# A change to a kernel

A Trainium2 kernel in Tile. Each change is traced through the code before it is run; then its result is given, and at the end why.

## The inputs

From the reference program:

~~~python
D_MODEL = 1024
BATCH = 1
SEQ = 2048
DEPTH = 1
DEC_BATCH = 1
DEC_SEQ = 32
PAST_LEN = 128
CHUNK = 64
HEAD_DIM = 64
N_HEADS_A = 4
N_HEADS_B = 8
WIDTH_A = N_HEADS_A * 2 * HEAD_DIM
WIDTH_B = N_HEADS_B * HEAD_DIM
MIX_WIDTH = WIDTH_A + WIDTH_B
IN_COLS = 3 * WIDTH_A + 3 * WIDTH_B
D_FF = 4 * D_MODEL
D_PLE = 256
N_BUCKETS = 32
MAX_DISTANCE = 128
BAND_CHUNKS = 8
WINDOW_B = BAND_CHUNKS * CHUNK
BAND_LEN = WINDOW_B + CHUNK
REL_CLIP = 128
Q_BLOCK = 128
EPS = 1e-6
SUBLN_EPS = 1e-5
NEG = -1e30
kernel_name = "hymba_diff_band_stream_step"
_drawn_inputs = setup_inputs
def setup_inputs(seed: int = 0) -> dict:
    key = jax.random.key(seed)
    ks = jax.random.split(key, 32)
    f32 = jnp.float32
    nrm = lambda k, shape, s: jax.random.normal(k, shape, f32) * s
    cache_b_len = min(WINDOW_B, PAST_LEN)
    return {
        "x_prompt": nrm(ks[0], (BATCH, SEQ, D_MODEL), 1.0),
        "x_sample": nrm(ks[1], (DEC_BATCH, DEC_SEQ, D_MODEL), 1.0),
        "cache_a_k": nrm(ks[2], (DEPTH, DEC_BATCH, PAST_LEN, N_HEADS_A, 2, HEAD_DIM), 1.0),
        "cache_a_v": nrm(ks[3], (DEPTH, DEC_BATCH, PAST_LEN, N_HEADS_A, 2 * HEAD_DIM), 1.0),
        "cache_b_k": nrm(ks[4], (DEPTH, DEC_BATCH, cache_b_len, N_HEADS_B, HEAD_DIM), 1.0),
        "cache_b_v": nrm(ks[5], (DEPTH, DEC_BATCH, cache_b_len, N_HEADS_B, HEAD_DIM), 1.0),
        "p_prompt": nrm(ks[6], (DEPTH, BATCH, SEQ, D_PLE), 1.0),
        "p_sample": nrm(ks[7], (DEPTH, DEC_BATCH, DEC_SEQ, D_PLE), 1.0),
        "t5_table": nrm(ks[8], (N_BUCKETS, N_HEADS_A), 0.5),
        "g_attn": 1.0 + nrm(ks[9], (DEPTH, D_MODEL), 0.02),
        "w_in": nrm(ks[10], (DEPTH, D_MODEL, IN_COLS), D_MODEL ** -0.5),
        "lambda_q1": nrm(ks[11], (DEPTH, HEAD_DIM), 0.1),
        "lambda_k1": nrm(ks[12], (DEPTH, HEAD_DIM), 0.1),
        "lambda_q2": nrm(ks[13], (DEPTH, HEAD_DIM), 0.1),
        "lambda_k2": nrm(ks[14], (DEPTH, HEAD_DIM), 0.1),
        "subln_g": 1.0 + nrm(ks[15], (DEPTH, 2 * HEAD_DIM), 0.02),
        "band_table": nrm(ks[16], (DEPTH, 2 * REL_CLIP + 1, N_HEADS_B), 0.5),
        "out_norm_b": 1.0 + nrm(ks[17], (DEPTH, WIDTH_B), 0.02),
        "w_out": nrm(ks[18], (DEPTH, MIX_WIDTH, D_MODEL), MIX_WIDTH ** -0.5),
        "g_mlp": 1.0 + nrm(ks[19], (DEPTH, D_MODEL), 0.02),
        "w_up": nrm(ks[20], (DEPTH, D_MODEL, D_FF), D_MODEL ** -0.5),
        "w_down": nrm(ks[21], (DEPTH, D_FF, D_MODEL), D_FF ** -0.5),
        "w_ple_gate": nrm(ks[22], (DEPTH, D_MODEL, D_MODEL), D_MODEL ** -0.5),
        "w_ple_proj": nrm(ks[23], (DEPTH, D_PLE, D_MODEL), D_PLE ** -0.5),
        "g_final": 1.0 + nrm(ks[24], (D_MODEL,), 0.02),
    }
def setup_inputs(seed=0):
    import zlib
    import numpy as np
    out = dict(_drawn_inputs(seed))
    spreads = {}
    factors = {'lambda_k2': 3.428,
     'subln_g': 6.488,
     'out_norm_b': 5.487,
     'g_mlp': 3.777,
     'g_final': 2.847}
    for name, (base, spread) in spreads.items():
        noise = np.random.default_rng([zlib.crc32(name.encode()), seed]).standard_normal(out[name].shape)
        drawn = base * np.exp(spread * noise) if base else spread * noise
        out[name] = __import__('jax').numpy.asarray(drawn.astype(out[name].dtype))
    for name, factor in factors.items():
        out[name] = (out[name] * factor).astype(out[name].dtype)
    return out
~~~

## The kernel

This version passes the check below. Parts that the changes do not touch are left out, as marked.

~~~python
import math
from contextlib import ExitStack
import numpy as np
import concourse.bacc as bacc
import concourse.bass as bass
import concourse.tile as tile
from concourse import mybir
from concourse.bass_utils import run_bass_kernel_spmd
from concourse.masks import make_identity
F32 = mybir.dt.float32
F32R = mybir.dt.float32r
AF = mybir.ActivationFunctionType
ALU = mybir.AluOpType
AX = mybir.AxisListType
PSUM = bass.MemoryType.PSUM
P = 128
D = 1024
SP = 2048
SS = 32
T = SP + SS
# ... lines 21 to 24 left out
DPLE = 256
# ... lines 26 to 29 left out
BLK = 544
SUBS = {
# ... lines 32 to 36 left out
BN = {0: 512, 1: 512, 2: 512, 3: 544}
HALVES = [(0, 1), (2, 3)]
def toks(b):
    out = []
    for i in range(4):
        out.append((i * P, P))
    if b == 3:
        out.append((512, SS))
# ... lines 45 to 49 left out
def onehots():
    oa = np.zeros((32, 384), np.float32)
    for d in range(383):
        oa[t5_bucket(d - 255), d] = 1.0
    ob = np.zeros((P, 2, 768), np.float32)
    for d in range(767):
        i = max(d - 639, -128) + 128
# ... lines 57 to 65 stand in the diff
    def __init__(self, tc, a):
        self.tc = tc
        self.nc = tc.nc
        self.a = a
    def dma(self, dst, src):
        if dst.dtype == F32R:
            dst = dst.bitcast(F32)
        if src.dtype == F32R:
            src = src.bitcast(F32)
        self.nc.sync.dma_start(dst, src)
    def split(self, hi, lo, raw, hi_eng="act", lo_eng="pool"):
        nc = self.nc
        if hi_eng == "act":
            nc.scalar.activation(hi, raw, AF.Copy)
        else:
            nc.vector.tensor_copy(hi, raw)
        eng = nc.gpsimd if lo_eng == "pool" else nc.vector
        eng.tensor_tensor(lo, raw, hi.bitcast(F32), op=ALU.subtract)
    def wunit(self, src, shape, hi_eng="act", lo_eng="pool"):
        nc = self.nc
        raw = self.wp.tile([P] + shape, F32, tag="wr", bufs=2, name="wr")
        self.dma(raw, src)
        hi = self.wp.tile([P] + shape, F32R, tag="wh", bufs=3, name="wh")
        lo = self.wp.tile([P] + shape, F32R, tag="wl", bufs=3, name="wl")
        self.split(hi, lo, raw, hi_eng, lo_eng)
        return hi, lo
    def mm3(self, ps, terms, start=True, stop=True):
        nc = self.nc
        n = len(terms)
        for i, (lh, ll, rh, rl) in enumerate(terms):
# ... lines 96 to 98 left out
    def rsqrt(self, pool, src, n, scale, eps, eng, tag="rs", np_=P):
        nc = self.nc
        v = pool.tile([P, n], F32, tag=tag + "v", name="rsv")[:np_]
        nc.scalar.activation(v, src, AF.Copy, scale=scale, bias=eps)
        y0 = pool.tile([P, n], F32, tag=tag + "y", name="rsy")[:np_]
        nc.scalar.activation(y0, v, AF.Ln)
        nc.scalar.activation(y0, y0, AF.Exp, scale=-0.5)
# ... lines 106 to 129 left out
        self.g_b = cols("g_b_s", a["out_norm_b"][0], 4)
        self.g_sub = cols("g_sub_s", a["subln_g"][0], 1)
        nc.vector.tensor_scalar(self.g_sub, self.g_sub, 1.0 - LAM_INIT, None, op0=ALU.mult)
    def lam(self, cp, wk):
        nc, a = self.nc, self.a
        lv = wk.tile([P, 4, HD], F32, name="lv")
        for i, n in enumerate(("lambda_q1", "lambda_k1", "lambda_q2", "lambda_k2")):
            self.dma(lv[:, i], a[n].broadcast_to([P, HD]))
        pr = wk.tile([P, 2, HD], F32, name="lpr")
        nc.vector.tensor_tensor(pr[:, 0], lv[:, 0], lv[:, 1], op=ALU.mult)
        nc.vector.tensor_tensor(pr[:, 1], lv[:, 2], lv[:, 3], op=ALU.mult)
        s = wk.tile([P, 2], F32, name="lsum")
        nc.vector.tensor_reduce(s, pr, axis=AX.X, op=ALU.add)
# ... lines 143 to 146 left out
        nc.vector.tensor_scalar(self.nlam, self.nlam, -LAM_INIT, None, op0=ALU.add)
    def biases(self, wk, ps):
        nc, a = self.nc, self.a
        oa = wk.tile([32, 384], F32, name="oa")
        self.dma(oa, a["onehot_a"])
        ob = wk.tile([P, 2, 768], F32, name="ob")
        self.dma(ob, a["onehot_b"])
        ta = wk.tile([32, 4], F32, name="ta")
# ... lines 155 to 168 stand in the diff
        self.dba = self.dram([4, P * 384], F32, "dba")
        self.dbb = self.dram([8, P * 768], F32, "dbb")
        self.dma(
            self.dba.rearrange("h (r c) -> h r c", c=384), va.unsqueeze(1).broadcast_to([4, P, 384])
        )
        self.dma(
            self.dbb.rearrange("h (r c) -> h r c", c=768), vb.unsqueeze(1).broadcast_to([8, P, 768])
        )
    def dram(self, shape, dt, name):
        return self.dp.tile(shape, dt, name=name)
# ... lines 179 to 193 left out
    def scratch(self):
        self.xT = self.dram([P, 8, T], F32, "xT")
        self.qS = self.dram([8, 2, P, T], F32, "qS")
        self.kS = self.dram([8, 2, P, KC], F32, "kS")
        self.vS = [self.dram([KC, D], F32, "vSa"), self.dram([KC, D], F32, "vSb")]
# ... lines 199 to 209 stand in the diff
            self.dma(x[:n], self.xsrc(t0, n))
            a32 = pp.tile([P, 8, P], F32, tag="a32", name="a32")
            st = pp.tile([P, 1], F32, tag="st", name="st")
            nc.scalar.activation(
# ... lines 214 to 226 stand in the diff
                nc.scalar.activation(xt[:, 4 * h : 4 * h + 4, :n], xp[:, :, :n], AF.Copy)
                for k in range(4):
                    kk = 4 * h + k
                    nc.vector.scalar_tensor_tensor(
                        a32[:, kk, :n], xp[:, k, :n], self.g_attn[:, kk : kk + 1], rb[:, :n],
                        op0=ALU.mult, op1=ALU.mult,
# ... lines 233 to 239 stand in the diff
        return [(0, 512 * b, 512), (512, SP + PAST, SS)]
    def proj(self, half, grp, acts, sg, mm, tp):
        nc, a = self.nc, self.a
        W = a["w_in"][0]
        base = 1536 * grp
# ... lines 245 to 248 left out
        for c in range(2):
            col = base + 1024 + 256 * c
            wv = W[:, col : col + 256].rearrange("(k p) c -> p k c", p=P)
            u = [self.wunit(wv[:, 4 * i : 4 * i + 4], [4, 256]) for i in range(2)]
            for b in half:
                aH, aL = acts[b]
                for c0, n in toks(b):
                    t0 = 512 * b + c0
                    ps = mm.tile([P, 512], F32, tag="mm", name="vps")
                    self.mm3(
                        ps[:n, :256],
                        [
                            (aH[:, k, c0 : c0 + n], aL[:, k, c0 : c0 + n], u[k // 4][0][:, k % 4], u[k // 4][1][:, k % 4])
# ... lines 262 to 264 left out
                    raw = sg.tile([P, 256], F32, tag="vraw", bufs=2, name="vraw")
                    nc.scalar.activation(raw[:n], ps[:n, :256], AF.Copy)
                    hl = sg.tile([P, hc, 2, dv], F32R, tag="vhl", bufs=2, name="vhl")
                    r3 = raw.rearrange("p (h d) -> p h d", d=dv)
                    self.split(hl[:n, :, 0], hl[:n, :, 1], r3[:n], "dve", "pool")
                    row = t0 if t0 < SP else t0 + PAST
# ... lines 271 to 274 left out
                    if t0 >= SP:
                        self.dma(vo_s[0:n, 256 * c : 256 * c + 256], raw[:n])
                    elif grp == 0:
                        self.dma(vo_p[t0 : t0 + n, 256 * c : 256 * c + 256], raw[:n])
                    elif t0 >= SP - 512:
# ... lines 280 to 285 stand in the diff
                col = base + 512 * kind + P * g
                wh, wl = self.wunit(W[:, col : col + P].rearrange("(k p) c -> p k c", p=P), [8, P])
                for b in half:
                    aH, aL = acts[b]
                    hi = sg.tile([P, BLK], F32R, tag="qh", bufs=2, name="qh")
                    lo = sg.tile([P, BLK], F32R, tag="ql", bufs=2, name="ql")
                    if kind == 1:
                        raw = sg.tile([P, BLK], F32, tag="kr", bufs=2, name="kr")
                    for s0, n in SUBS[b]:
                        ps = mm.tile([P, 512], F32, tag="mm", name="qps")
                        self.mm3(
                            ps[:, :n],
                            [
                                (wh[:, k], wl[:, k], aH[:, k, s0 : s0 + n], aL[:, k, s0 : s0 + n])
# ... lines 300 to 302 left out
                        h_, l_ = hi[:, s0 : s0 + n], lo[:, s0 : s0 + n]
                        if kind == 0:
                            nc.scalar.activation(h_, ps[:, :n], AF.Copy, scale=0.125)
                            nc.vector.scalar_tensor_tensor(
                                l_, ps[:, :n], 0.125, h_.bitcast(F32), op0=ALU.mult, op1=ALU.subtract
                            )
                        else:
                            r_ = raw[:, s0 : s0 + n]
                            nc.scalar.activation(r_, ps[:, :n], AF.Copy)
                            self.split(h_, l_, r_, "dve", "pool")
                    if kind == 0:
                        for i, t in enumerate((hi, lo)):
                            self.dma(self.qS[gi, i, :, 512 * b : 512 * b + BN[b]], t[:, : BN[b]])
                        continue
# ... lines 317 to 322 stand in the diff
                            nc.tensor.transpose(tps[:, i], raw[:, i * P : i * P + P], self.ident)
                        kn = sg.tile([P, 4, P], F32, tag="kn", bufs=2, name="kn")
                        nc.scalar.activation(kn, tps, AF.Copy)
                        t0 = 512 * b if grp == 0 else 0
                        self.dma(
                            ko_p[t0 : t0 + 512, P * g : P * g + P].rearrange("(i p) c -> p i c", p=P), kn
                        )
                    if b == 3:
                        tps = tp.tile([P, 4, P], F32, tag="mm", name="ktp2")
                        nc.tensor.transpose(tps[:SS, 0], raw[:, 512:544], self.ident)
                        kn = sg.tile([P, 4, P], F32, tag="kn", bufs=2, name="kn2")
                        nc.scalar.activation(kn[:SS, 0], tps[:SS, 0], AF.Copy)
                        self.dma(ko_s[:, P * g : P * g + P], kn[:SS, 0])
    def caches(self, sg, tp):
        nc, a = self.nc, self.a
        for grp in range(2):
            nh, dv = (4, 128) if grp == 0 else (8, 64)
            ck = a["cache_a_k"] if grp == 0 else a["cache_b_k"]
            cv = a["cache_a_v"] if grp == 0 else a["cache_b_v"]
            kn = sg.tile([P, 512], F32, tag="kn", bufs=2, name="ckn")
            self.dma(kn, ck)
            tps = tp.tile([P, 4, P], F32, tag="mm", name="ctp")
            for g in range(4):
                nc.tensor.transpose(tps[:, g], kn[:, P * g : P * g + P], self.ident)
            hi = sg.tile([P, BLK], F32R, tag="qh", bufs=2, name="ckh")[:, :512]
            lo = sg.tile([P, BLK], F32R, tag="ql", bufs=2, name="ckl")[:, :512]
            tf = tps.rearrange("p a b -> p (a b)")
            nc.scalar.activation(hi, tf, AF.Copy)
            nc.vector.tensor_tensor(lo, tf, hi.bitcast(F32), op=ALU.subtract)
            for i, t in enumerate((hi, lo)):
                for g in range(4):
                    self.dma(
                        self.kS[4 * grp + g, i, :, SP : SP + PAST], t[:, P * g : P * g + P]
                    )
            for c in range(2):
                raw = sg.tile([P, 256], F32, tag="vraw", bufs=2, name="cvr")
                self.dma(raw, cv[:, 256 * c : 256 * c + 256])
                hl = sg.tile([P, nh // 2, 2, dv], F32R, tag="vhl", bufs=2, name="cvhl")
                r3 = raw.rearrange("p (h d) -> p h d", d=dv)
                self.split(hl[:, :, 0], hl[:, :, 1], r3, "dve", "pool")
                self.dma(
                    self.vS[grp][SP : SP + PAST, 512 * c : 512 * c + 512],
                    hl.rearrange("p a b d -> p (a b d)"),
                )
# ... lines 367 to 392 left out
    def attn_a_pair(self, g, j, kt, ba, pool, ps_s, ps_t, ps_o):
        nc = self.nc
        samp = j is None
        if samp:
            tiles = [None]
            t0, nq = SP, SS
        else:
            tiles = [2 * j, 2 * j + 1]
            t0, nq = 256 * j, 256
        q = self.load_q(pool, g, t0, nq, (0, 1))
        ws = []
        for qi, t in enumerate(tiles):
# ... lines 405 to 409 left out
            else:
# ... lines 411 to 416 left out
                pos = 0
                for i in range(nb):
                    n = P * ((nfar // P - pos // P + nb - i - 1) // (nb - i))
                    blocks.append((pos, n, None))
                    pos += n
# ... lines 422 to 428 stand in the diff
            z = pool.tile([P, 2, 8], F32, tag="z", bufs=2, name="z")
            for bi, (k0, n, near) in enumerate(blocks):
                for m in range(2):
                    s = ps_s.tile([P, 512], F32, tag="s", name="s")[:nr, :n]
                    for hl in range(2):
# ... lines 434 to 436 left out
                    dst = e[m][:nr, k0 - kb : k0 - kb + n]
                    nmx = nm[:nr, m, bi : bi + 1]
                    if near is None:
                        nc.vector.tensor_reduce(nmx, s, axis=AX.X, op=ALU.max, negate=True)
                        src = s
                    else:
                        nc.vector.tensor_tensor_reduce(
                            dst, s, ba[:nr, near : near + n], 1.0, -3e38, ALU.add, ALU.max, nmx
                        )
                        nc.vector.tensor_scalar(nmx, nmx, -1.0, None, op0=ALU.mult)
                        src = dst
# ... lines 448 to 481 left out
        for c0 in range(0, len(kts), 4):
# ... lines 483 to 498 left out
            for qi, w in enumerate(ws):
# ... lines 500 to 503 left out
                tp = ps_t.tile([P, 4, P], F32, tag="tp", name="tpp")
# ... lines 505 to 524 left out
        sq = pool.tile([P, 256], F32, tag="sq", bufs=1, name="sq")[:, :nq]
        nc.gpsimd.tensor_tensor(sq, os_, os_, op=ALU.mult)
# ... lines 527 to 529 left out
        ss = ps_o.tile([P, 256], F32, tag="o", name="ss")[:, :nq]
        nc.tensor.matmul(ss, self.ones, sh, start=True, stop=False)
        nc.tensor.matmul(ss, self.ones, sl_, start=False, stop=True)
# ... lines 533 to 557 left out
    def attn_b_pair(self, h, j, kt, v, kb, bb, pool, ps_s, ps_t, ps_o):
# ... lines 559 to 561 left out
        if samp:
            tiles, t0, nq = [None], SP, SS
        else:
            tiles, t0, nq = [2 * j, 2 * j + 1], 256 * j, 256
# ... lines 566 to 570 left out
        for qi, t in enumerate(tiles):
# ... lines 572 to 586 left out
            st = pool.tile([P, 5], F32, tag="st", bufs=3, name="stb")[:nr]
# ... lines 588 to 603 left out
            for x0 in range(0, len(kts), 4):
                ch = kts[x0 : x0 + 4]
                tp = ps_t.tile([P, 4, P], F32, tag="tp", name="tpb")
# ... lines 607 to 622 left out
        else:
            s0 = [i for i, _ in spans[0]]
            s1 = [i for i, _ in spans[1]]
            both = [i for i in s0 if i in s1]
            order = [(i, P, 0, 256) for i in both]
            order += [(i, P, 0, 128) for i in s0 if i not in s1]
            order += [(i, P, 128, 256) for i in s1 if i not in s0]
# ... lines 630 to 632 left out
                nc.tensor.matmul(
                    o[:, qa:qb], vt, pt[:kn, i - kfirst, qa:qb],
                    start=x == 0 and y == 0, stop=x == len(order) - 1 and y == 1,
                )
        t1 = pool.tile([64, 256], F32, tag="t1", bufs=2, name="t1")[:, :nq]
# ... lines 638 to 649 stand in the diff
            for k in range(2):
                hi = sg.tile([P, BLK], F32R, tag="qh", bufs=2, name="pph")
# ... lines 652 to 658 stand in the diff
                            tp[:, P * i : P * i + m], pn[:m, c0 // P + i, P * k : P * k + P], self.ident[:m, :m]
                        )
                    nc.scalar.activation(hi[:, c0 : c0 + w], tp[:, :w], AF.Copy)
                    nc.vector.tensor_tensor(
                        lo[:, c0 : c0 + w], tp[:, :w], hi[:, c0 : c0 + w].bitcast(F32), op=ALU.subtract
# ... lines 664 to 745 stand in the diff
            y = r[:, s0 : s0 + sn]
            nc.scalar.activation(v, ss, AF.Copy, scale=scale, bias=EPS)
            nc.scalar.activation(y, v, AF.Ln)
            nc.scalar.activation(y, y, AF.Exp, scale=-0.5)
            nc.vector.tensor_tensor(v, v, y, op=ALU.mult)
# ... lines 751 to 757 stand in the diff
        us = {}
        for f in range(nf):
            ft = nf * ch + f
            wh, wl = self.wunit(Wu[:, P * ft : P * ft + P].rearrange("(k p) c -> p k c", p=P), [8, P])
            for b in blocks:
                h, cH, cL = st[b]
                uh = up.tile([P, up.aw], F32R, tag="u", name="uh")
                ul = up.tile([P, up.aw], F32R, tag="u", name="ul")
                us[f, b] = (uh, ul)
                for s0, sn in SUBS[b]:
                    ps = mm.tile([P, 512], F32, tag="mm", name="ups")[:, :sn]
                    self.mm3(
# ... lines 770 to 779 stand in the diff
        Wd = self.a["w_down"][0]
        nd = 8 // nf
        for dh in range(nf):
            wh, wl = self.wunit(
                Wd[P * nf * ch : P * nf * (ch + 1), P * nd * dh : P * nd * (dh + 1)].rearrange(
# ... lines 785 to 788 left out
            for d in range(nd):
                dd = nd * dh + d
                for b in blocks:
                    h = st[b][0]
                    for s0, sn in SUBS[b]:
                        ps = mm.tile([P, 512], F32, tag="mm", name="dps")[:, :sn]
                        self.mm3(
                            ps,
                            [
                                (
                                    wh[:, f, P * d : P * d + P],
                                    wl[:, f, P * d : P * d + P],
                                    us[f, b][0][:, s0 : s0 + sn],
                                    us[f, b][1][:, s0 : s0 + sn],
# ... lines 803 to 806 left out
                        hv = h[:, dd, s0 : s0 + sn]
                        nc.vector.tensor_tensor(hv, hv, ps, op=ALU.add)
    def mlp(self, blocks, st, wk, up, mm, md):
        nf = 2
# ... lines 811 to 824 stand in the diff
            for k in range(2):
                self.dma(pT[i][k][:, :n], self.pS[:, i, k, t0 : t0 + n])
        hH = act.tile([P, 8, act.aw], F32R, tag="act", name="hH")
        hL = act.tile([P, 8, act.aw], F32R, tag="act", name="hL")
        for k in range(8):
            self.split(hH[:, k, :n], hL[:, k, :n], h[:, k, :n], "act", "dve" if k % 2 else "pool")
        for dq in range(2):
# ... lines 832 to 834 left out
            for d4 in range(4):
                d = 4 * dq + d4
                wh, wl = self.wunit(Wg[:, P * d : P * d + P].rearrange("(k p) c -> p k c", p=P), [8, P])
                for s0, sn in SUBS[b]:
                    pg = md.tile([P, 512], F32, tag="mm", name="gps")[:, :sn]
                    self.mm3(
                        pg,
                        [(wh[:, k], wl[:, k], hH[:, k, s0 : s0 + sn], hL[:, k, s0 : s0 + sn]) for k in range(8)],
                    )
                    sg = up.tile([P, BLK], F32, tag="u", name="sig")[:, :sn]
                    nc.scalar.activation(sg, pg, AF.Abs)
                    nc.scalar.activation(sg, sg, AF.Exp, scale=-1.0)
                    nc.scalar.activation(sg, sg, AF.Ln, bias=1.0)
                    nc.vector.scalar_tensor_tensor(sg, pg, 0.0, sg, op0=ALU.min, op1=ALU.subtract)
                    nc.scalar.activation(sg, sg, AF.Exp)
                    pq = md.tile([P, 512], F32, tag="mm", name="pps")[:, :sn]
                    self.mm3(
                        pq,
                        [
                            (
                                ph[:, k, P * d4 : P * d4 + P],
                                pl[:, k, P * d4 : P * d4 + P],
                                pT[0][k][:, s0 : s0 + sn],
                                pT[1][k][:, s0 : s0 + sn],
                            )
                            for k in range(2)
                        ],
                    )
# ... lines 863 to 868 stand in the diff
            yns = []
            for q in range(2):
                yp = mm.tile([P, 512], F32, tag="mm", name="yp")
                for k in range(4):
                    nc.tensor.transpose(yp[:tn, P * k : P * k + P], h[:, 4 * q + k, c0 : c0 + tn], self.ident)
                yn = up.tile([P, BLK], F32, tag="u", name="yn")[:, :512]
                yns.append(yn)
                nc.vector.tensor_copy(yn[:tn], yp[:tn])
                junk = up.tile([P, BLK], F32, tag="u", name="junk")[:tn, :512]
                nc.scalar.activation(junk, yp[:tn], AF.Square, accum_out=st[:tn, q : q + 1])
            nc.vector.tensor_tensor(st[:tn, 0:1], st[:tn, 0:1], st[:tn, 1:2], op=ALU.add)
            r = self.rsqrt(fk, st[:tn, 0:1], 1, 1.0 / D, EPS, nc.vector, "rf", tn)
            dst = a["y_prompt"][0, tt : tt + tn] if tt < SP else a["y_sample"][0, tt - SP : tt - SP + tn]
            for q, yn in enumerate(yns):
                nc.vector.scalar_tensor_tensor(
# ... lines 884 to 889 stand in the diff
            def opened(stack, name, bufs, space=None, side="left"):
                kw = {} if space is None else {"space": space}
                return stack.enter_context(
                    tc.tile_pool(name=name, bufs=bufs, side=side, reuse_waits="tile", **kw)
                )
            nc.scalar.preload_act_table_set("natural_log_exp_and_others")
            cp = opened(top, "cp", 1)
            self.dp = opened(top, "dp", 1, bass.MemoryType.DRAM)
            self.wp = opened(top, "wp", 3)
            mm = opened(top, "mm", MM, PSUM)
            tp = mm
            psx = ExitStack()
            ps_s = opened(psx, "pss", 5 - MM, PSUM, "right")
            ps_t = opened(psx, "pst", 2, PSUM, "right")
            ps_o = opened(psx, "pso", 1, PSUM, "right")
            self.scratch()
            s12 = ExitStack()
            self.act = opened(s12, "act", 4)
            sg = opened(s12, "sg", 2)
# ... lines 909 to 935 stand in the diff
                self.attn_a(1, opened(x, "a1", 1, side="right"), ps_s, ps_t, ps_o)
# ... lines 937 to 977 stand in the diff
    "ka_p": (SP, 512),
    "va_p": (SP, 512),
    "kb_p": (512, 512),
    "vb_p": (512, 512),
# ... lines 982 to 1012 left out
~~~

## The check

Each version is built for the chip and then run in the instruction-level simulator with its race detector on. The run must end, and the outputs must be finite and agree with the reference within bounds. A version can fail by a data race, a semaphore race, a deadlock, NaN or inf, wrong values, a read of memory that it has not written, or a refusal by the build. The simulator fills memory that was never written with NaN and refuses most reads of bytes that still belong to an earlier tile. Tile gives a tile its slot at its first write; tiles of one tag take their slots in the order in which the code first writes them, while other ready work may be reordered; a deadlock over slots is found when the kernel is built.

## Change 1, to the kernel above

~~~diff
--- before.py
+++ after.py
@@ -57,9 +57,23 @@
         ob[i % P, i // P, d] = 1.0
     return oa, ob
 MM = 2
+def drain(gen):
+    for _ in gen:
+        pass
+def weave(main, side, step, i=0):
+    for _ in main:
+        if i % step == 0:
+            next(side, None)
+        i += 1
+    drain(side)
+class Lean:
+    def __init__(self, pool, cap):
+        self.pool, self.cap = pool, cap
+    def tile(self, *args, bufs=1, **kw):
+        return self.pool.tile(*args, bufs=max(bufs - self.cap, 1), **kw)
 class Sized:
-    def __init__(self, pool, aw):
-        self.pool, self.aw = pool, aw
+    def __init__(self, pool, aw, whole=False):
+        self.pool, self.aw, self.whole = pool, aw, whole
     def tile(self, *args, **kw):
         return self.pool.tile(*args, **kw)
 class Kern:
@@ -155,14 +169,14 @@
         self.dma(ta, a["t5_table"])
         tb = wk.tile([P, 2, 8], F32, name="tb")
         self.dma(tb, a["band_table"][0, 0:256].rearrange("(c p) h -> p c h", p=P))
-        pa = ps.tile([P, 512], F32, tag="mm", name="pa")
+        pa = ps.tile([P, 512], F32, tag="tp", name="pa")
         nc.tensor.matmul(pa[:4, :384], ta, oa, start=True, stop=True)
         va = wk.tile([4, 384], F32, name="va_row")
         nc.vector.tensor_copy(va, pa[:4, :384])
         nc.vector.tensor_scalar(va, va, va[:, 0:1], None, op0=ALU.subtract)
         vb = wk.tile([8, 768], F32, name="vb_row")
         for c0, n in ((0, 512), (512, 256)):
-            pb = ps.tile([P, 512], F32, tag="mm", name="pb")
+            pb = ps.tile([P, 512], F32, tag="tp", name="pb")
             for c in range(2):
                 nc.tensor.matmul(pb[:8, :n], tb[:, c], ob[:, c, c0 : c0 + n], start=c == 0, stop=c == 1)
             nc.vector.tensor_copy(vb[:, c0 : c0 + n], pb[:8, :n])
@@ -199,11 +213,13 @@
         self.oT = self.dram([P, 8, T], F32, "oT")
         self.hS = self.dram([P, 8, T], F32, "hS")
         self.rS = self.dram([P, T], F32, "rS")
+        self.rB = self.dram([P, T], F32, "rB")
         self.pS = self.dram([P, 2, 2, T], F32, "pS")
-    def prep(self, b, pp, mm):
-        nc = self.nc
-        aH = self.act.tile([P, 8, BLK], F32R, tag="act",  name="aH")
-        aL = self.act.tile([P, 8, BLK], F32R, tag="act",  name="aL")
+    def actpair(self):
+        return [self.act.tile([P, 8, BLK], F32R, tag="act", name=n) for n in ("aH", "aL")]
+    def prep(self, b, acts, pp, mm, tag):
+        nc = self.nc
+        aH, aL = acts[b]
         for c0, n in toks(b):
             t0 = 512 * b + c0
             x = pp.tile([P, D], F32, tag="x", name="x")
@@ -214,13 +230,13 @@
                 a32[:n].rearrange("p a b -> p (a b)"), x[:n], AF.Square, accum_out=st[:n]
             )
             r = self.rsqrt(pp, st[:n], 1, 1.0 / D, EPS, nc.vector, "r1", n)
-            rp = mm.tile([P, 512], F32, tag="mm", name="rp")
+            rp = mm.tile([P, 512], F32, tag=tag, name="rp")
             nc.tensor.transpose(rp[:, :n], r.broadcast_to([n, P]), self.ident[:n, :n])
             rb = pp.tile([P, P], F32, tag="rb", name="rb")
             nc.scalar.activation(rb[:, :n], rp[:, :n], AF.Copy)
             xt = pp.tile([P, 8, P], F32, tag="xt", name="xt")
             for h in range(2):
-                xp = mm.tile([P, 4, P], F32, tag="mm", name="xp")
+                xp = mm.tile([P, 4, P], F32, tag=tag, name="xp")
                 for k in range(4):
                     kk = 4 * h + k
                     nc.tensor.transpose(xp[:, k, :n], x[:n, kk * P : kk * P + P], self.ident[:n, :n])
@@ -233,7 +249,7 @@
                     )
             self.dma(self.xT[:, :, t0 : t0 + n], xt[:, :, :n])
             self.split(aH[:, :, c0 : c0 + n], aL[:, :, c0 : c0 + n], a32[:, :, :n], "dve", "pool")
-        return aH, aL
+            yield
     def ktok(self, b):
         if b < 3:
             return [(0, 512 * b, 512)]
@@ -280,6 +296,7 @@
                         self.dma(
                             vo_p[t0 - SP + 512 : t0 - SP + 512 + n, 256 * c : 256 * c + 256], raw[:n]
                         )
+                    yield
         for g in range(4):
             gi = 4 * grp + g
             for kind in range(2):
@@ -317,6 +334,7 @@
                     for i, t in enumerate((hi, lo)):
                         for c0, kc, n in self.ktok(b):
                             self.dma(self.kS[gi, i, :, kc : kc + n], t[:, c0 : c0 + n])
+                    yield
                     if grp == 0 or b == 3:
                         tps = tp.tile([P, 4, P], F32, tag="mm", name="ktp")
                         for i in range(4):
@@ -422,7 +440,7 @@
                 blocks.append((nfar, nkeys - nfar, 256 - (nkeys - nfar)))
             nb = len(blocks)
             e = [
-                pool.tile([P, 2048 if not self.small else 1024], F32, tag=f"e{m}", bufs=2, name="e")
+                pool.tile([P, 2048 if not self.small else 1024], F32, tag=f"e{m}", bufs=2 if m == 0 or self.small else 1, name="e")
                 for m in range(2)
             ]
             nm = pool.tile([P, 2, 8], F32, tag="nm", bufs=2, name="nm")
@@ -638,12 +656,12 @@
         nc.scalar.activation(t1, o[64:128, :nq], AF.Copy)
         nc.vector.tensor_tensor(t1, o[0:64, :nq], t1, op=ALU.add)
         self.dma(self.oT[64 * m : 64 * m + 64, gi, t0 : t0 + nq], t1)
-    def prep_p(self, sg, ps):
+    def prep_p(self, sg, wk, ps):
         nc, a = self.nc, self.a
         for b in range(4):
             t0 = 512 * b
             n = BN[b]
-            pn = sg.tile([P, 5, DPLE], F32, tag="pn", bufs=1, name="pn")
+            pn = wk.tile([P, 5, DPLE], F32, tag="pn", bufs=2, name="pn")
             self.dma(pn[:, :4], a["p_prompt"][0, 0, t0 : t0 + 512].rearrange("(i p) c -> p i c", p=P))
             if b == 3:
                 self.dma(pn[:SS, 4], a["p_sample"][0, 0])
@@ -652,7 +670,7 @@
                 lo = sg.tile([P, BLK], F32R, tag="ql", bufs=2, name="ppl")
                 pieces = [(0, 512)] + ([(512, SS)] if b == 3 else [])
                 for c0, w in pieces:
-                    tp = ps.tile([P, 512], F32, tag="mm", name="ppt")
+                    tp = ps.tile([P, 512], F32, tag="tp", name="ppt")
                     for i in range(max(w // P, 1)):
                         m = min(w, P)
                         nc.tensor.transpose(
@@ -664,82 +682,93 @@
                     )
                 self.dma(self.pS[:, 0, k, t0 : t0 + n], hi[:, :n])
                 self.dma(self.pS[:, 1, k, t0 : t0 + n], lo[:, :n])
-    def outproj(self, b, wk, act, hp, mm):
-        nc, a = self.nc, self.a
-        n = BN[b]
-        t0 = 512 * b
-        W = a["w_out"][0]
-        w_ = act.aw
-        h = hp.tile([P, 8, w_], F32, tag="h", name="h")
-        self.dma(h[:, :, :n], self.xT[:, :, t0 : t0 + n])
-        oact = [act.tile([P, 8, w_], F32R, tag="act", name="oact") for _ in range(2)]
-        sq = wk.tile([P, BLK], F32, tag="acc", bufs=1, name="sqacc")[:, :n]
-        def load_o(k):
-            t = wk.tile([P, BLK], F32, tag="tmp", bufs=3, name="oraw")[:, :n]
-            self.dma(t, self.oT[:, k, t0 : t0 + n])
-            return t
+    def raw_o(self, wk, k, t0, n):
+        t = wk.tile([P, BLK], F32, tag="tmp", bufs=4, name="oraw")[:, :n]
+        self.dma(t, self.oT[:, k, t0 : t0 + n])
+        return t
+    def onorm(self, b, wk, ps, tag):
+        nc = self.nc
+        n, t0 = BN[b], 512 * b
+        sq = wk.tile([P, BLK], F32, tag="acc", bufs=2, name="sqacc")[:, :n]
         for k in range(4, 8):
-            raw = load_o(k)
+            raw = self.raw_o(wk, k, t0, n)
             if k == 4:
                 nc.scalar.activation(sq, raw, AF.Square)
             else:
                 nc.scalar.activation(raw, raw, AF.Square)
                 nc.gpsimd.tensor_tensor(sq, sq, raw, op=ALU.add)
-        for k in range(4):
-            self.split(oact[0][:, k, :n], oact[1][:, k, :n], load_o(k), "act", "dve")
-        r = self.colnorm(sq, n, SUBS[b], 1.0 / 512, wk, mm)
-        for k in range(4, 8):
-            raw = load_o(k)
-            nc.vector.scalar_tensor_tensor(
-                raw, raw, self.g_b[:, k - 4 : k - 3], r, op0=ALU.mult, op1=ALU.mult
-            )
-            self.split(oact[0][:, k, :n], oact[1][:, k, :n], raw, "act", "dve")
-        sq = wk.tile([P, BLK], F32, tag="acc", bufs=1, name="sqacc2")[:, :n]
+        self.colnorm(sq, b, 1.0 / 512, wk, ps, tag, self.rB)
+    def oload(self, b, wk, up):
+        nc = self.nc
+        n, t0 = BN[b], 512 * b
+        if up.whole:
+            oact = [up.tile([P, 8, up.aw], F32R, tag="act", name="oact") for _ in range(2)]
+            oact = [[t[:, k, :n] for k in range(8)] for t in oact]
+        else:
+            oact = [[up.tile([P, up.aw], F32R, tag="u", name="ou")[:, :n] for k in range(8)] for _ in range(2)]
+        r = wk.tile([P, BLK], F32, tag="r", bufs=2, name="rb")[:, :n]
+        self.dma(r, self.rB[:, t0 : t0 + n])
+        for k in range(8):
+            raw = self.raw_o(wk, k, t0, n)
+            if k >= 4:
+                nc.vector.scalar_tensor_tensor(
+                    raw, raw, self.g_b[:, k - 4 : k - 3], r, op0=ALU.mult, op1=ALU.mult
+                )
+            self.split(oact[0][k], oact[1][k], raw, "act", "dve")
+        return oact
+    def outproj(self, b, wk, oact, ps, acc):
+        nc, a = self.nc, self.a
+        n, t0 = BN[b], 512 * b
+        W = a["w_out"][0]
+        sq = wk.tile([P, BLK], F32, tag="acc", bufs=2, name="sqacc2")[:, :n]
+        acc.append(sq)
         for d in range(8):
             wh, wl = self.wunit(W[:, P * d : P * d + P].rearrange("(k p) c -> p k c", p=P), [8, P])
+            h = wk.tile([P, BLK], F32, tag="tmp", bufs=4, name="hd")[:, :n]
+            self.dma(h, self.xT[:, d, t0 : t0 + n])
             for s0, sn in SUBS[b]:
-                ps = mm.tile([P, 512], F32, tag="mm", name="ops")[:, :sn]
+                p = ps.tile([P, 512], F32, tag="mm", name="ops")[:, :sn]
                 self.mm3(
-                    ps,
+                    p,
                     [
-                        (wh[:, k], wl[:, k], oact[0][:, k, s0 : s0 + sn], oact[1][:, k, s0 : s0 + sn])
+                        (wh[:, k], wl[:, k], oact[0][k][:, s0 : s0 + sn], oact[1][k][:, s0 : s0 + sn])
                         for k in range(8)
                     ],
                 )
-                nc.vector.tensor_tensor(h[:, d, s0 : s0 + sn], h[:, d, s0 : s0 + sn], ps, op=ALU.add)
+                nc.vector.tensor_tensor(h[:, s0 : s0 + sn], h[:, s0 : s0 + sn], p, op=ALU.add)
             if d == 0:
-                nc.scalar.activation(sq, h[:, d, :n], AF.Square)
+                nc.scalar.activation(sq, h, AF.Square)
             else:
-                tmp = wk.tile([P, BLK], F32, tag="tmp", bufs=3, name="tmp")[:, :n]
-                nc.scalar.activation(tmp, h[:, d, :n], AF.Square)
+                tmp = wk.tile([P, BLK], F32, tag="tmp", bufs=4, name="tmp")[:, :n]
+                nc.scalar.activation(tmp, h, AF.Square)
                 nc.gpsimd.tensor_tensor(sq, sq, tmp, op=ALU.add)
-            self.dma(self.hS[:, d, t0 : t0 + n], h[:, d, :n])
-        r = self.colnorm(sq, n, SUBS[b], 1.0 / D, wk, mm)
-        self.dma(self.rS[:, t0 : t0 + n], r)
-    def cnorm(self, b, wk, act):
-        nc = self.nc
-        n = BN[b]
-        t0 = 512 * b
-        r = wk.tile([P, BLK], F32, tag="r", bufs=1, name="rl")[:, :n]
-        self.dma(r, self.rS[:, t0 : t0 + n])
+            self.dma(self.hS[:, d, t0 : t0 + n], h)
+            yield
+    def cnorm(self, b, wk, act, out):
+        nc = self.nc
+        n, t0 = BN[b], 512 * b
         cH = act.tile([P, 8, act.aw], F32R, tag="act", name="cH")
         cL = act.tile([P, 8, act.aw], F32R, tag="act", name="cL")
+        out[b] = (cH, cL)
+        r = wk.tile([P, BLK], F32, tag="r", bufs=2, name="rl")[:, :n]
+        self.dma(r, self.rS[:, t0 : t0 + n])
         for k in range(8):
-            tmp = wk.tile([P, BLK], F32, tag="tmp", bufs=3, name="tmp")[:, :n]
+            tmp = wk.tile([P, BLK], F32, tag="tmp", bufs=4, name="tmp")[:, :n]
             self.dma(tmp, self.hS[:, k, t0 : t0 + n])
             nc.vector.scalar_tensor_tensor(
                 tmp, tmp, self.g_mlp[:, k : k + 1], r, op0=ALU.mult, op1=ALU.mult
             )
             self.split(cH[:, k, :n], cL[:, k, :n], tmp, "act", "dve" if k % 2 else "pool")
-        return cH, cL
-    def colnorm(self, sq, n, subs, scale, wk, tp):
-        nc = self.nc
+            yield
+    def colnorm(self, sq, b, scale, wk, tp, tag, dst):
+        nc = self.nc
+        n, t0, subs = BN[b], 512 * b, SUBS[b]
         sh = wk.tile([P, BLK], F32R, tag="sh", bufs=1, name="sh")[:, :n]
         sl = wk.tile([P, BLK], F32R, tag="sl", bufs=1, name="sl")[:, :n]
         self.split(sh, sl, sq, "act", "dve")
-        r = wk.tile([P, BLK], F32, tag="r", bufs=1, name="r")[:, :n]
+        r = wk.tile([P, BLK], F32, tag="r", bufs=2, name="r")[:, :n]
         for s0, sn in subs:
-            ss = tp.tile([P, 512], F32, tag="mm", name="css")[:, :sn]
+            ss = tp.tile([P, 512], F32, tag=tag, name="css")[:, :sn]
             nc.tensor.matmul(ss, self.ones, sh[:, s0 : s0 + sn], start=True, stop=False)
             nc.tensor.matmul(ss, self.ones, sl[:, s0 : s0 + sn], start=False, stop=True)
             v = sq[:, s0 : s0 + sn]
@@ -751,7 +780,7 @@
             nc.vector.tensor_tensor(v, v, y, op=ALU.mult)
             nc.vector.tensor_scalar(v, v, -0.5, 1.5, op0=ALU.mult, op1=ALU.add)
             nc.vector.tensor_tensor(y, y, v, op=ALU.mult)
-        return r
+        self.dma(dst[:, t0 : t0 + n], r)
     def mlp_up(self, ch, nf, blocks, st, wk, up, mm):
         nc = self.nc
         Wu = self.a["w_up"][0]
@@ -770,10 +799,10 @@
                         ps,
                         [(wh[:, k], wl[:, k], cH[:, k, s0 : s0 + sn], cL[:, k, s0 : s0 + sn]) for k in range(8)],
                     )
-                    r = wk.tile([P, BLK], F32, tag="tmp", bufs=3, name="relu")[:, :sn]
+                    r = wk.tile([P, BLK], F32, tag="tmp", bufs=4, name="relu")[:, :sn]
                     nc.scalar.activation(r, ps, AF.Relu)
-                    nc.vector.tensor_tensor(r, r, r, op=ALU.mult)
-                    self.split(uh[:, s0 : s0 + sn], ul[:, s0 : s0 + sn], r, "act", "dve")
+                    nc.scalar.activation(r, r, AF.Square)
+                    self.split(uh[:, s0 : s0 + sn], ul[:, s0 : s0 + sn], r, "act", "pool")
         return us
     def mlp_down(self, ch, nf, blocks, us, st, wk, mm):
         nc = self.nc
@@ -811,14 +840,14 @@
         prev = None
         for ch in range(DFF // (P * nf)):
             us = self.mlp_up(ch, nf, blocks, st, wk, up, mm)
+            yield
             if prev is not None:
                 self.mlp_down(ch - 1, nf, blocks, prev, st, wk, md)
             prev = us
         self.mlp_down(ch, nf, blocks, prev, st, wk, md)
-    def final(self, b, h, up, act, fk, mm, md):
+    def gate(self, b, h, up, act, md):
         nc, a = self.nc, self.a
-        n = BN[b]
-        t0 = 512 * b
+        n, t0 = BN[b], 512 * b
         Wg, Wp = a["w_ple_gate"][0], a["w_ple_proj"][0]
         pT = [[up.tile([P, BLK], F32R, tag="u", name="pT") for _ in range(2)] for _ in range(2)]
         for i in range(2):
@@ -863,6 +892,10 @@
                     nc.vector.tensor_tensor(sg, sg, pq, op=ALU.mult)
                     hv = h[:, d, s0 : s0 + sn]
                     nc.gpsimd.tensor_tensor(hv, hv, sg, op=ALU.add)
+                yield
+    def final(self, b, h, up, fk, mm):
+        nc, a = self.nc, self.a
+        t0 = 512 * b
         for c0, tn in toks(b):
             tt = t0 + c0
             st = fk.tile([P, 2], F32, tag="fst", bufs=3, name="fst")
@@ -884,6 +917,7 @@
                     yn[:tn], yn[:tn], r, self.gf[:tn, 512 * q : 512 * q + 512], op0=ALU.mult, op1=ALU.mult
                 )
                 self.dma(dst[:, 512 * q : 512 * q + 512], yn[:tn])
+            yield
     def run(self):
         tc, nc, a = self.tc, self.nc, self.a
         with ExitStack() as top:
@@ -909,27 +943,44 @@
             self.consts(cp)
             with ExitStack() as x:
                 pp = opened(x, "pp0", 3, side="right")
-                acts = {b: self.prep(b, pp, mm) for b in HALVES[0]}
+                acts = {b: self.actpair() for b in HALVES[0]}
+                for b in HALVES[0]:
+                    drain(self.prep(b, acts, pp, ps_s, "s"))
+            ppx = ExitStack()
+            pp = opened(ppx, "pp", 1)
+            drain(self.proj(HALVES[0], 0, acts, sg, mm, tp))
             with ExitStack() as x:
                 wk = opened(x, "setup", 1, side="right")
                 self.lam(cp, wk)
-                self.biases(wk, tp)
-            pp = opened(s12, "pp", 1)
-            self.proj(HALVES[0], 0, acts, sg, mm, tp)
+                self.biases(wk, ps_t)
+                self.prep_p(sg, wk, ps_t)
             self.small = True
+            mark = tc.tile_snap_priority()
             with ExitStack() as x:
                 self.attn_a(0, opened(x, "a0", 1, side="right"), ps_s, ps_t, ps_o)
-            self.proj((0,), 1, acts, sg, mm, tp)
-            acts[2] = self.prep(2, pp, mm)
-            self.proj((1,), 1, acts, sg, mm, tp)
-            acts[3] = self.prep(3, pp, mm)
-            self.caches(sg, tp)
+            drain(self.proj((0,), 1, acts, sg, mm, tp))
+            def lifted(gen):
+                while True:
+                    with tc.high_priority(tc.tile_snap_priority() - mark):
+                        done = next(gen, self) is self
+                    if done:
+                        return
+                    yield
+            acts[2] = self.actpair()
+            weave(self.proj((1,), 1, acts, sg, mm, tp), lifted(self.prep(2, acts, pp, mm, "mm")), 3)
+            acts[3] = self.actpair()
             with ExitStack() as x:
                 self.attn_b(0, opened(x, "b0", 1, side="right"), ps_s, ps_t, ps_o)
-            self.proj(HALVES[1], 0, acts, sg, mm, tp)
-            self.prep_p(sg, mm)
-            self.proj((2,), 1, acts, sg, mm, tp)
-            self.proj((3,), 1, acts, sg, mm, tp)
+            weave(self.proj((2,), 1, acts, sg, mm, tp), lifted(self.prep(3, acts, pp, mm, "mm")), 3)
+            ppx.close()
+            self.caches(sg, tp)
+            drain(self.proj(HALVES[1], 0, acts, sg, mm, tp))
+            drain(self.proj((3,), 1, acts, sg, mm, tp))
+            acc, cn, st = {}, {}, {}
+            with ExitStack() as x:
+                wk = opened(x, "on", 1)
+                for b in HALVES[0]:
+                    self.onorm(b, Lean(wk, 1), mm, "mm")
             s12.close()
             self.small = False
             with ExitStack() as x:
@@ -937,41 +988,64 @@
             with ExitStack() as x:
                 self.attn_b(1, opened(x, "b1", 1, side="right"), ps_s, ps_t, ps_o)
             wk = opened(top, "wk", 1)
+            fk = opened(top, "fk", 1)
+            self.gf = fk.tile([P, D], F32, name="gf")
+            self.dma(self.gf, a["g_final"].unsqueeze(0).broadcast_to([P, D]))
             sq_ = ExitStack()
-            actq = Sized(opened(sq_, "actq", 2), 512)
+            actq = Sized(opened(sq_, "actq", 2), 512, True)
+            def norms(b, act, ps):
+                self.colnorm(acc[b][0], b, 1.0 / D, wk, ps, "mm", self.rS)
+                yield
+                yield from self.cnorm(b, wk, act, cn)
+            acc = {b: [] for b in range(4)}
+            o = self.oload(0, wk, actq)
+            drain(self.outproj(0, wk, o, mm, acc[0]))
+            with ExitStack() as x:
+                oq = Sized(opened(x, "oq", 2), 512, True)
+                o = self.oload(1, wk, oq)
+                weave(self.outproj(1, wk, o, mm, acc[1]), norms(0, actq, mm), 1, 1)
             hq = opened(sq_, "hq", 1)
             uq = Sized(opened(sq_, "uq", 8), 512)
-            for b in HALVES[0]:
-                self.outproj(b, wk, actq, hq, mm)
-            for b in HALVES[0]:
-                c = self.cnorm(b, wk, actq)
-                h = hq.tile([P, 8, 512], F32, tag="h", name="h")
-                self.dma(h, self.hS[:, :, 512 * b : 512 * b + 512])
-                self.mlp((b,), {b: (h,) + c}, wk, uq, mm, mm)
-                self.dma(self.hS[:, :, 512 * b : 512 * b + 512], h)
+            def hload(pool, w, b):
+                h = pool.tile([P, 8, w], F32, tag="h", name="h")
+                self.dma(h[:, :, : BN[b]], self.hS[:, :, 512 * b : 512 * b + BN[b]])
+                return h
+            h = hload(hq, 512, 0)
+            m = self.mlp((0,), {0: (h,) + cn[0]}, wk, uq, mm, mm)
+            next(m)
+            self.colnorm(acc[1][0], 1, 1.0 / D, wk, mm, "mm", self.rS)
+            drain(m)
+            drain(self.gate(0, h, uq, actq, mm))
+            drain(self.cnorm(1, wk, actq, cn))
+            f = self.final(0, h, uq, fk, mm)
+            next(f)
+            h = hload(hq, 512, 1)
+            weave(self.mlp((1,), {1: (h,) + cn[1]}, wk, uq, mm, mm), f, 1)
+            ox = Lean(opened(top, "ox", 1, side="right"), 3)
+            hh = opened(top, "hh", 2, side="right")
+            up = Sized(opened(top, "uh", 16, side="right"), BLK)
+            for i in HALVES[1]:
+                self.onorm(i, ox, ps_t, "tp")
+            o = self.oload(2, ox, up)
+            drain(self.gate(1, h, uq, actq, mm))
+            drain(self.final(1, h, uq, fk, mm))
             sq_.close()
             psx.close()
             md = opened(top, "md", 8 - MM, PSUM, "right")
-            fk = opened(top, "fk", 1, side="right")
-            self.gf = fk.tile([P, D], F32, name="gf")
-            self.dma(self.gf, a["g_final"].unsqueeze(0).broadcast_to([P, D]))
-            hh = opened(top, "hh", 2, side="right")
-            up = Sized(opened(top, "uh", 16, side="right"), BLK)
-            act = Sized(opened(top, "acth", 4), BLK)
-            for b in HALVES[0]:
-                self.outproj(b + 2, wk, act, hh, mm)
-                h = hh.tile([P, 8, BLK], F32, tag="h", name="h")
-                self.dma(h[:, :, :512], self.hS[:, :, 512 * b : 512 * b + 512])
-                self.final(b, h, up, act, fk, mm, md)
-            st = {}
-            for b in HALVES[1]:
-                c = self.cnorm(b, wk, act)
-                h = hh.tile([P, 8, BLK], F32, tag="h", name="h")
-                self.dma(h[:, :, : BN[b]], self.hS[:, :, 512 * b : 512 * b + BN[b]])
-                st[b] = (h,) + c
-            self.mlp(HALVES[1], st, wk, up, mm, md)
-            for b in HALVES[1]:
-                self.final(b, st[b][0], up, act, fk, mm, md)
+            act = Sized(opened(top, "acth", 4), BLK, True)
+            drain(self.outproj(2, wk, o, md, acc[2]))
+            o = self.oload(3, wk, act)
+            g = self.outproj(3, wk, o, md, acc[3])
+            next(g)
+            self.colnorm(acc[2][0], 2, 1.0 / D, wk, mm, "mm", self.rS)
+            weave(g, self.cnorm(2, wk, act, cn), 1)
+            self.colnorm(acc[3][0], 3, 1.0 / D, wk, mm, "mm", self.rS)
+            drain(self.cnorm(3, wk, act, cn))
+            st = {b: (hload(hh, BLK, b),) + cn[b] for b in HALVES[1]}
+            drain(self.mlp(HALVES[1], st, wk, up, mm, md))
+            drain(self.gate(2, st[2][0], up, act, md))
+            weave(self.gate(3, st[3][0], up, act, md), self.final(2, st[2][0], up, fk, mm), 2, 1)
+            drain(self.final(3, st[3][0], up, fk, mm))
 OUTS = {
     "y_prompt": (1, SP, D),
     "y_sample": (1, SS, D),
~~~

### Trace

1. The diff, hunk by hunk.
 - Helpers `drain`, `weave`, `Lean` (lowers `bufs`) and a `whole` flag on `Sized`.
 - `biases` and `prep_p` move to PSUM tag "tp"; `pn` moves to the setup pool with 2 buffers.
 - `prep` becomes a generator, takes its act tiles from `actpair` and a PSUM tag; `proj` yields.
 - `e1` drops to one buffer when not small; scratch `rB` is added.
 - `outproj` splits into `onorm`, `oload`, `outproj`; `cnorm` yields; `colnorm` stores to DRAM.
 - The relu square moves to ScalarE, the low split to GpSimd.
 - `mlp` yields between up and down; `final` splits into `gate` and `final`.
 - `run` is reordered, weaving `mlp((1,))` with `final(0)` over pools `hq` (1), `uq` (8), `mm` (2).

2. PSUM tags in the first phase. `prep` runs in `ps_s` under "s" (3 banks), `biases` and `prep_p` in `ps_t` under "tp" (2 banks). Each tile is 512 fp32, one bank, and those are the tags the attention code uses. The pools total 2+3+2+1 = 8 banks, so no new slot appears.

3. Act slots: could `prep(2)` block `proj((1,), 1)`? Pool `act` has 4 slots, filled by `acts[0]` and `acts[1]`. `acts[2]` is first written after `proj((0,), 1)`, the last reader of `acts[0]`. `acts[3]` is first written inside `proj((2,), 1)`, after `proj((1,), 1)` has read `acts[1]` for the last time. Both find released slots.

4. Does `e1` with one buffer block the second query tile? `ws` carries state of both tiles into the later loop. There, `for qi, w in ws:` holds one `tp` tile directly beneath it, with no map loop between, which suggests the two maps are already combined. The combining lines are left out, so this stays undecided and is given no weight.

5. `rB` and `rS`. `onorm` writes `rB` through `colnorm` before `oload` reads it: blocks 0 and 1 in the "on" pool, 2 and 3 in `ox`. For blocks 2 and 3, oT comes from the second attention passes, which precede. `rS` of block 0 is written by `norms` before `cnorm(0)`, and that of block 1 between `next(m)` and `drain(self.cnorm(1, ...))`. Tile tracks these DRAM tiles, so the reads have writers.

6. Operand legality of the MLP edit. `nc.scalar.activation(r, r, AF.Square)` is in SBUF. The GpSimd subtract takes `raw` = `r` and `hi` in SBUF, never PSUM, as the Trainium skill requires of GpSimd. Legal.

7. Space at its largest. Left: wp 8 x 4096 = 32768; wk 10 x 2176 = 21760; fk about 4300; acth 4 x 17408 = 69632. Right: ox 5 x 2176 = 10880; hh 34816; up 34816. The sum is about 208972 bytes, against about 212992 usable by the Trainium skill. About 4000 bytes remain for `cp`, whose full contents are left out; its shown tiles are small gains. No refusal can be derived.

8. Slots of `hq` around the weave. `hq` is opened with 1 buffer. `f = self.final(0, h, uq, fk, mm)` keeps block 0's `h`; `next(f)` emits only chunk 0 of four. Then `h = hload(hq, 512, 1)` writes a second tile of tag "h". Can that write get the slot? Block 0's tile is released only after its last accessor, the transposes `h[:, 4 * q + k, c0 : c0 + tn]` of chunk 3. Chunks 1, 2 and 3 come from the weave, after the `hload`. So block 1's load waits for chunk 3, which is not yet a deadlock if chunk 3 can run ahead.

9. Run the weave with step 1:
 - ch 0: `mlp_up(0)`, yield, final chunk 1. `prev` is None, so no down.
 - ch 1: `mlp_up(1)`, yield, final chunk 2, then `mlp_down(0)`.
 - ch 2: `mlp_up(2)`, yield, final chunk 3, then `mlp_down(1)`.

 Can chunk 3 complete before `mlp_down(0)`? `mlp_down(0)` ends each group in `nc.vector.tensor_tensor(hv, hv, ps, op=ALU.add)` on block 1's `h`, so its first `ps` cannot be released before the load lands. `md` here is `mm`, tag "mm", 2 slots. The first two `dps` tiles fill both. Chunk 3's `yp` is also tag "mm" and comes later in code, so it cannot pass them. Load waits for chunk 3, chunk 3 for an "mm" slot, that slot for the add, and the add for the load: a closed cycle.

10. Independent check on `uq`, 8 slots. With `nf = 2` and one block, `mlp_up` takes 2 x 2 = 4 tiles of tag "u". At ch 0, us0 holds 4, and chunk 1's two `yn` and two `junk` fit the other 4. At ch 1, us1 takes 4 more once those are freed: 8 of 8 held, since us0 is released only by `mlp_down(0)`. Chunk 2 then writes `yp` of q = 0 and q = 1 into both "mm" slots, and `nc.vector.tensor_copy(yn[:tn], yp[:tn])` needs a ninth "u" slot. `mlp_down(0)` would free four, but its `dps` tile comes after both `yp` in tag "mm". Both `yp` need `yn` and `junk` to be released. This cycle closes even earlier, before the `h` one matters.

11. Might reordering rescue either? Reordering moves ready work, but `mlp_down(0)` needs a slot of a tag whose earlier tiles hold every slot. First-write order within a tag is fixed by the code. The cycles do not depend on timing or priority.

12. Remaining places. In `weave(self.gate(3...), self.final(2...), 2, 1)`, `st[2]` and `st[3]` sit in `hh` with 2 slots, `up` has 16, and `md` is a separate six-bank pool, so no such cycle appears. `oload(2, ox, up)` takes 16 of 16 "u" slots, freed by `outproj(2)` without another "u" write before it. The earlier weave of `outproj(1)` with `norms(0, actq, mm)` has its operands in `oq`, and `cnorm(0)` takes the `actq` pair after `outproj(0)`; it closes.

13. Weighing: two slot cycles are certain in the weave of `mlp((1,))` with `final(0)`, the "u"/"mm" one met first, and both would be found at build. The space sum and `e1` are unproven. The forecast is a deadlock over slots.

Verdict before the run: it deadlocks (chance of passing: 5 in 100).

### Result

The version deadlocked.

~~~text
DeadlockException: Deadlock detected!
Tile h_21510 (needed by I-21511, InstDMACopy from kernel.py::89) is waiting for a slot of tag 'h' (without tag= or offset=, a tile's tag is its name) of pool 'hq' (bufs=1); all of that tag's slots are held by h_18577.
Tile dps_21736 (needed by I-21737, InstMatmult from kernel.py::110) is waiting for a slot of tag 'mm' of pool 'mm' (bufs=2); all of that tag's slots are held by yp_21698, yp_21707.
Tile wh_21846 (needed by I-21848, InstActivation from kernel.py::93) is waiting for a slot of tag 'wh' (without tag= or offset=, a tile's tag is its name) of pool 'wp' (bufs=3); all of that tag's slots are held by wh_21732, wh_21770, wh_21808.
Tile yn_21703 (needed by I-21704, InstTensorCopy from kernel.py::909) is waiting for a slot of tag 'u' of pool 'uq' (bufs=8); all of that tag's slots are held by uh_21518, uh_21556, uh_21627, uh_21665, ul_21519, ul_21557, ul_21628, ul_21666.
Tile wr_21953 (needed by I-21954, InstDMACopy from kernel.py::89) is waiting for a slot of tag 'wr' (without tag= or offset=, a tile's tag is its name) of pool 'wp' (bufs=2); all of that tag's slots are held by wr_21844, wr_21915.
If the tiles on a line above must be live at the same time, raise bufs= for their tag or give some of them another tag.
  line 1072, in kernel: with tile.TileContext(nc, schedule_with_timeline_sim=True) as tc:
~~~

## Trying a fix

Steps 8 to 10 found this fault. In the message `h_21510` waits for `h_18577`, `dps_21736` for `yp_21698` and `yp_21707`, and `yn_21703` for the eight `uh`/`ul` tiles of `uq`. The `wh` and `wr` lines wait behind these.

~~~diff
--- before.py
+++ after.py
@@ -1019,5 +1019,6 @@
             drain(self.cnorm(1, wk, actq, cn))
             f = self.final(0, h, uq, fk, mm)
-            next(f)
+            for _ in range(3):
+                next(f)
             h = hload(hq, 512, 1)
             weave(self.mlp((1,), {1: (h,) + cn[1]}, wk, uq, mm, mm), f, 1)
~~~

Only chunk 3 of `final(0)` stays woven, after `mlp_up(0)`: four "u" tiles there plus its two `yn` and two `junk` make 8 of 8. It frees `hq` before any `dps` tile, so both cycles open. No tile grows, so the space total stands. The risk lies in the later phases, which the deadlock may have hidden, and in the left-out contents of `cp`; the counts of `uh`, `acth` and `hh` close. Chance of passing: 85 in 100.

The patched version passed the check.

The run confirms that the patched lines remove both slot cycles and that no later phase fails the check; the patched version was not run on a chip. It did not test the `h` cycle apart from the "u" one. The patch cures the fault and keeps every pool. It gives up the weaving of chunks 1 and 2 of `final(0)` with `mlp((1,))`; chunk 3 stays woven.

## Why change 1 failed

The rule that decides the case is first-write order within a tag: a `dps` tile cannot pass `yp` tiles that the code writes before it, even when it alone would lead to free slots. It comes from the check's stated rules. Before the change `final` was never woven with `mlp`, so no chunk stood between an `mlp_up` and the `mlp_down` that frees its tiles.

On a chip. The build stops while the instructions are being ordered, so no program exists and nothing reaches a chip.

The trace in hindsight. Step 4 misquotes the line `for qi, w in enumerate(ws):`. Step 10 decided the case, and its count holds. Step 9's cycle through `h` is sound from the code; the message shows its `h` wait, but no `dps` of block 1 had got a slot, so the rest of that cycle was not seen in a run. The patched version has neither cycle, since all of block 0's chunks are emitted before block 1's second `mlp_up` and first `dps`. Steps 4 and 7 rested on left-out lines (the map combining and `cp`), and step 4 guessed. The patched version keeps the single `e1` buffer and the same pools, and its pass settles both doubts for the check, as well as the weaves of step 12.

To carry over. When a change weaves two generators that share small pools, list for each turn which tiles of each tag stay live across a yield, and check that the code which frees them does not wait, through a slot of any tag, for work that itself waits for those tiles to be freed.
